# A change to a kernel

A Trainium2 kernel in Tile. Each change is traced through the code before it is run; then its result is given, and at the end why.

## The inputs

From the reference program:

~~~python
D_MODEL = 1024
BATCH = 1
SEQ = 256
DEPTH = 2
CHUNK = 64
HEAD_DIM = 128
MIX_WIDTH = D_MODEL
RET_WIDTH = MIX_WIDTH // 2
SB_WIDTH = MIX_WIDTH - RET_WIDTH
N_RET_HEADS = RET_WIDTH // HEAD_DIM
N_SB_HEADS = SB_WIDTH // HEAD_DIM
D_FF = ((8 * D_MODEL // 3 + 255) // 256) * 256
SB_BLOCK = 128
ROPE_BASE = 10000.0
EPS = 1e-6
IN_WIDTHS = (RET_WIDTH, RET_WIDTH, RET_WIDTH, RET_WIDTH, SB_WIDTH, SB_WIDTH, SB_WIDTH)
IN_WIDTH = sum(IN_WIDTHS)
IN_SPLITS = tuple(int(c) for c in np.cumsum(IN_WIDTHS)[:-1])
GRID_W = 64
CTX_LEN = 256
N_MOD = 9
D_FF_2 = int(math.ceil(8 * D_MODEL / 3 / 128)) * 128
FFN_RES = 0.5
NEG_INF = -1e30
A_WIDTH = D_MODEL // 4
A_HEADS = 4
A_HEAD_DIM = A_WIDTH // A_HEADS
CHUNK_2 = 128
B_WIDTH = D_MODEL // 2
B_HEADS = 4
B_V_DIM = B_WIDTH // B_HEADS
B_QK_DIM = B_V_DIM // 2
C_WIDTH = D_MODEL // 4
C_HEAD_DIM = 64
C_HEADS = C_WIDTH // C_HEAD_DIM
C_KV_HEADS = 2
C_GROUP = C_HEADS // C_KV_HEADS
WINDOW = 128
BLK = 128
W_UV_A = 2 * A_WIDTH
def setup_inputs(seed=0):
    out = dict(first_inputs(seed))
    for name, value in second_inputs(seed + 1).items():
        if name != "x":
            out[name + "_2"] = value
    return out
def setup_inputs(seed=0):
    import zlib
    import numpy as np
    out = dict(_drawn_inputs(seed))
    spreads = {}
    factors = {'ret_norm_g': 5.776,
     'sb_norm_g': 3.325,
     'norm2_g': 3.087,
     'final_g': 2.813,
     'norm_pre_2': 4.546,
     'norm_post_2': 5.186,
     'gmlp_v_gain_2': 25.357,
     'gmlp_b_s_2': 73.425,
     'diff_subln_2': 200.0,
     'swa_sink_2': 8.0}
    for name, (base, spread) in spreads.items():
        noise = np.random.default_rng([zlib.crc32(name.encode()), seed]).standard_normal(out[name].shape)
        drawn = base * np.exp(spread * noise) if base else spread * noise
        out[name] = __import__('jax').numpy.asarray(drawn.astype(out[name].dtype))
    for name, factor in factors.items():
        out[name] = (out[name] * factor).astype(out[name].dtype)
    return out
~~~

## The kernel

This version passes the check below. Parts that the changes do not touch are left out, as marked.

~~~python
import math
from contextlib import ExitStack
import numpy as np
import concourse.bass as bass
import concourse.tile as tile
from concourse import mybir
from concourse._compat import with_exitstack
F32 = mybir.dt.float32
F32R = mybir.dt.float32r
I32 = mybir.dt.int32
AF = mybir.ActivationFunctionType
ALU = mybir.AluOpType
AX = mybir.AxisListType
PSUM = bass.MemoryType.PSUM
P = 128
D = 1024
S = 256
KT = D // P
DEPTH = 2
DFF = 2816
NJ = DFF // P
EPS = 1e-6
NMOD = 9
IN1 = 3584
GC = 256
GW = 1024
R_SLOTS = 5
# ... lines 28 to 42 stand in the diff
C_TRI = 0
C_VALID = 128
C_NEG = 256
C_ONED = 384
# ... lines 47 to 53 left out
TABLES = (("base", N_BASE), ("rope1", N_ROPE1), ("sb1", N_SB1), ("c2", N_C2), ("dec", N_DEC))
def const_tables():
    f = np.float32
    t = {n: np.zeros((P, w), f) for n, w in TABLES}
# ... lines 58 to 64 stand in the diff
    rope1[:64, C_COS1:C_COS1 + S] = rope1[64:, C_COS1:C_COS1 + S] = np.cos(ang)
    rope1[:64, C_SIN1:C_SIN1 + S] = np.sin(ang)
    rope1[64:, C_SIN1:C_SIN1 + S] = -np.sin(ang)
    i = np.arange(P)
# ... lines 69 to 101 left out
        self.start = None
        self.hl = None
class Unit:
# ... lines 105 to 111 stand in the diff
        super().__init__()
        self.name, self.prio = name, prio
    def add(self, pe, fn, grans=(), deps=()):
        u = Unit(pe, fn, tuple(grans), tuple(deps), self)
        for g in u.grans:
            g.left += 1
        self.append(u)
        return u
def plan(streams, r_slots):
    pos = {s: 0 for s in streams}
    t = 0.0
    order, grans = [], []
# ... lines 124 to 127 left out
    while any(pos[s] < len(s) for s in streams):
        best = None
        for s in streams:
# ... lines 131 to 144 left out
            for g in u.grans:
# ... lines 146 to 153 left out
                    n_new += 1
                    start = max(start, rdy)
                else:
# ... lines 157 to 163 stand in the diff
        _, s, u, start = best
        pos[s] += 1
        for g in u.grans:
            if g.idx is None:
                g.idx = len(grans)
# ... lines 169 to 187 left out
def tile_two_blocks(ctx: ExitStack, tc, io, out):
    nc = tc.nc
    V, A, PE, G = nc.vector, nc.scalar, nc.tensor, nc.gpsimd
    ctx.enter_context(tc.manual_schedule())
    cpool = ctx.enter_context(tc.tile_pool(name="cpool", bufs=1))
    raw_p = ctx.enter_context(tc.tile_pool(name="raw_p", bufs=RAW_SLOTS))
    hl_p = ctx.enter_context(tc.tile_pool(name="hl_p", bufs=R_SLOTS))
    wk = ctx.enter_context(tc.tile_pool(name="wk", bufs=1))
    sm = ctx.enter_context(tc.tile_pool(name="sm", bufs=4))
    ps_mm = ctx.enter_context(tc.tile_pool(name="ps_mm", bufs=8, space=PSUM))
# ... lines 198 to 219 stand in the diff
        return wk.tile(shape, F32, tag="t1k", name=name, bufs=4)
    def at_ps(shape, name):
        return ps_mm.tile(shape, F32, tag="mm", name=name)
    def mm_ps(shape, name):
        return ps_mm.tile(shape, F32, tag="mm", name=name)
    def st_ps(name):
        return ps_mm.tile([P, 512], F32, tag="mm", name=name)
    WIDTH = {"m": P, "k": GC, "row": 512}
    def wsl(g, part, k, c0, n):
        w = WIDTH[g.kind]
        return g.hl[:, part, k * w + c0:k * w + c0 + n]
    def mm3(ps, lh, ll, rh, rl, first, last):
        PE.matmul(ps, lh, rh, start=first, stop=False)
        PE.matmul(ps, lh, rl, start=False, stop=False)
        PE.matmul(ps, ll, rh, start=False, stop=last)
# ... lines 235 to 244 left out
    def rsqrt_small(v):
# ... lines 246 to 249 left out
        V.tensor_single_scalar(y.bitcast(I32), v.bitcast(I32), 1, op=ALU.logical_shift_right)
# ... lines 251 to 253 left out
        for _ in range(3):
# ... lines 255 to 263 left out
    def rstd_from(ps, n, inv):
        v = sm.tile([P, 16], F32, tag="rs_v", name="rs_v")[:, :n]
        V.tensor_scalar(v, ps, inv, EPS, op0=ALU.mult, op1=ALU.add)
        return rsqrt_small(v)
    def bcast(rb, y):
# ... lines 269 to 363 stand in the diff
                y = ytile[c]
                ps = mm_ps([P, 2, S], "mm_c")
                proj(ps[:, 0, :], gg[j], y)
                proj(ps[:, 1, :], gu[j], y)
                sg = t1k([P, S], "sg")
# ... lines 369 to 371 left out
                if j == 0:
                    abox["t"] = wk.tile([P, 4, 2, S], F32R, tag=f"B{c}", name=f"a{c}")
                hl = abox["t"][:, j % 4]
                A.copy(hl[:, 0, :], a)
# ... lines 376 to 386 stand in the diff
            if j >= 2 and j % 2 == 0:
                row(j // 2 - 1)
        return row(NJ // 2 - 1)
    def load_m(ap, n):
        return [Gran(ap[:, i * P:(i + 1) * P].rearrange("(k p) n -> p k n", p=P), "m") for i in range(n)]
    def load_k(ap, n):
        return [[Gran(ap[512 * e:512 * (e + 1), i * GC:(i + 1) * GC].rearrange("(k p) n -> p k n", p=P), "k")
                 for e in range(2)] for i in range(n)]
    def load_rows(ap, n):
        return [[Gran(ap[i * GC:(i + 1) * GC, 512 * e:512 * (e + 1)].rearrange("(k p) n -> p k n", p=P), "row")
                 for e in range(2)] for i in range(n)]
    def load_mix(ap, n, kcols):
        return [load_k(ap[:, i * GC:(i + 1) * GC], 1)[0] if i in kcols else load_m(ap[:, i * GC:(i + 1) * GC], 2)
                for i in range(n)]
    sx = Stream("x", 2)
# ... lines 402 to 425 stand in the diff
        rows = t2k([P, 4, P], "rows")
        r0, r1, r2, r3 = (rows[:, i, :] for i in range(4))
        def ld(r, at, src, n):
            G.dma_start(r[at:at + n, :], src)
# ... lines 430 to 441 left out
        lp = t2k([P, DEPTH, 4, 64], "lp")
        G.dma_start(lp.rearrange("p l i d -> p (l i d)"),
                    io["diff_lambda_2"].rearrange("l i d -> (l i d)").unsqueeze(0).to_broadcast([P, DEPTH * 256]))
        G.dma_start(sinkt.rearrange("p l h -> p (l h)"),
# ... lines 446 to 453 stand in the diff
        for r, (at, m) in zip(rows, n):
# ... lines 455 to 466 stand in the diff
        sl = sm.tile([P, DEPTH, 2], F32, tag="sl", name="sl", bufs=1)
        V.tensor_reduce(sl, pr, axis=AX.X, op=ALU.add)
        el = sm.tile([P, DEPTH, 2], F32, tag="el", name="el", bufs=1)
        A.activation(el, sl, AF.Exp)
        for l in range(DEPTH):
            li = 0.8 - 0.6 * math.exp(-0.3 * l)
            V.scalar_tensor_tensor(lamt[:, l:l + 1], el[:, l, 0:1], li, el[:, l, 1:2],
# ... lines 474 to 507 stand in the diff
                    post = vecs[:, V_POST + (l * 3 + j) * 8:V_POST + (l * 3 + j) * 8 + 8]
# ... lines 509 to 523 stand in the diff
        V.tensor_sub(o[:, 1, k:k + n, :], src, o[:, 0, k:k + n, :])
    def block1_layer(l, dep):
        gw = load_mix(io["w_in"][l], IN1 // GC, (4, 5, 12, 13))
        B = {}
        def alloc1():
            kq = wk.tile([P, 2, 4, S], F32, tag="k2", name="kq")
            vg = wk.tile([P, 2, 4 * S], F32, tag="v2", name="vg1")
            skq = wk.tile([P, 2, 4, S], F32, tag="A0", name="skq")
            svo = wk.tile([P, 2, 4 * S], F32, tag="A1", name="svo")
            B["rk"], B["rq"], B["sk"], B["sq"] = kq[:, 0], kq[:, 1], skq[:, 0], skq[:, 1]
            B["rv"] = vg[:, 0].rearrange("p (b n) -> p b n", b=2)
# ... lines 535 to 541 stand in the diff
            def fn():
                ps = mm_ps([P, 2, S], "mm_c")
                for m in range(2):
                    proj(ps[:, m, :], gw[gi][m], ytile[X])
# ... lines 546 to 548 left out
                dst = B[name][:, 2 * hb:2 * hb + 2, :]
                t2 = t2k([P, 2, S], "rt")
# ... lines 551 to 557 left out
        def plain(name, gi, scale):
            def fn():
                ps = mm_ps([P, 2, S], "mm_c")
                for m in range(2):
                    proj(ps[:, m, :], gw[gi][m], ytile[X])
                hb = gi % 2
                dst = B[name][:, 2 * hb:2 * hb + 2, :]
                if name == "rg":
                    A.activation(dst, ps, AF.Silu)
                elif scale != 1.0:
                    A.mul(dst, ps, scale)
                else:
                    A.copy(dst, ps)
            return fn
        def tokm(name, gi):
            def fn():
                ps = mm_ps([P, 2, GC], "mm_c")
                proj_t(ps, gw[gi], ytile[X])
                hb = gi % 2
                A.copy(B[name][:, :, hb * GC:(hb + 1) * GC], ps)
            return fn
        order = [(rope("rk", 2), 2, "rk0"), (rope("rq", 0), 0, "rq0"), (tokm("rv", 4), 4, "rv0"),
                 (rope("rk", 3), 3, "rk1"), (rope("rq", 1), 1, "rq1"), (tokm("rv", 5), 5, "rv1"),
                 (plain("sk", 10, 1.0), 10, "sk0"), (plain("sq", 8, 128 ** -0.5), 8, "sq0"),
                 (tokm("sv", 12), 12, "sv0"), (plain("sk", 11, 1.0), 11, "sk1"),
                 (plain("sq", 9, 128 ** -0.5), 9, "sq1"), (tokm("sv", 13), 13, "sv1"),
# ... lines 584 to 589 stand in the diff
            PE.matmul(ps[:, P:S], v[:, 1, h * P:(h + 1) * P], w[:, S:S + P], start=False, stop=True)
        def scores(ps, k, q, h):
            PE.matmul(ps[:, 0:S], k[:, h, 0:P], q[:, h, :], start=True, stop=True)
            PE.matmul(ps[:, S:S + P], k[:, h, P:S], q[:, h, P:S], start=True, stop=True)
# ... lines 594 to 615 left out
        def head_stats(src, name):
            def f():
                ps = st_ps("st_h")
                for h in range(4):
                    for b in range(2):
                        PE.matmul(ps[:, 2 * h + b:2 * h + b + 1], B[src][:, h, b * P:(b + 1) * P], onec[:, 0:1],
                                  start=True, stop=True)
                B[name] = rstd_from(ps[:, :8], 8, 1.0 / P)
            return f
        sbu = []
        for h in range(4):
# ... lines 627 to 633 stand in the diff
                A.activation(e, e, AF.Exp, scale=-1.0)
                A.activation(e, e, AF.Ln, bias=1.0)
                sp = t2k([P, 384], "sp")
# ... lines 637 to 660 left out
        def rapply():
            otile[X] = wk.tile([P, 2, KT, S], F32R, tag="y0", name="o0")
            for hb in range(2):
                rb = st_ps("st_rb")
# ... lines 665 to 673 left out
        def sapply():
            for hb in range(2):
                rb = st_ps("st_rb")
# ... lines 677 to 690 left out
        usa = sat.add(8 * MM4 / 2, sapply, deps=[(us, 1800.0)])
        go = load_rows(io["w_out"][l], 4)
        for i in range(4):
            dep = [(ura, 2500.0)] if i == 0 else ([(usa, 2500.0)] if i == 2 else ())
# ... lines 695 to 724 stand in the diff
        nk = 4 if c == X else 2
        n = nk * P
        n0 = nk - 2
        half = slice(S, 2 * S) if c == X else slice(0, S)
        ev = {}
# ... lines 730 to 748 left out
        def step(name, fn, g, deps=(), after=None):
# ... lines 750 to 766 left out
        def roped(name, gi, dst_of, scale, nop, deps=()):
            box = {}
            def fn():
                if name == "kb0":
                    alloc()
                ps = colps(gi)
                t = dst_of() if c == H else t2k([P, 2, S], "kr")
                if scale == 1.0:
                    A.copy(t, ps)
                else:
                    A.mul(t, ps, scale)
                box["t"] = t
# ... lines 779 to 782 left out
            def fn():
                ps = mm_ps([P, 2, GC], "mm_c")
                proj_t(ps, gw[7 + i], ytile[c])
                A.copy(K2["v"][:, n0:n0 + 2, i * GC:(i + 1) * GC], ps)
# ... lines 787 to 789 left out
            def fn():
                ps = colps(9)
                t = t2k([P, 2, S], "kcr")
                A.copy(t, ps)
                box["t"] = t
            def after():
                t = box["t"]
                ps = at_ps([P, 512], "at_t")
# ... lines 798 to 806 left out
            def fn():
                ps = mm_ps([P, 2, GC], "mm_c")
                proj_t(ps, gw[1], ytile[c])
                vf = B["gv"]
                A.activation(vf, ps, AF.Gelu_apprx_tanh)
                v = vf.rearrange("p b n -> p (b n)").rearrange("p (a d) -> p a d", d=64)
                q = t2k([P, 8, 64], "t2")
                V.tensor_mul(q, v, v)
                ss = sm.tile([P, 8], F32, tag="gss", name="gss", bufs=2)
                V.tensor_reduce(ss, q, axis=AX.X, op=ALU.add)
                r = rstd_from(ss, 8, 1.0 / 64)
                V.tensor_mul(v, v, r.unsqueeze(2).to_broadcast([P, 8, 64]))
                V.tensor_mul(vf, vf, K2["vg"].unsqueeze(1).to_broadcast([P, 2, GC]))
            step("v", fn, gw[1])
        def uvu():
            def fn():
                A.activation(B["gu"], colps(0), AF.Gelu_apprx_tanh)
# ... lines 824 to 832 left out
        if c == H or l == DEPTH - 1:
# ... lines 834 to 851 left out
            late.append(lambda: main.add(4 * MM, wst))
        uvv()
        roped("qb0", 2, lambda: B["q"][:, 0:2, :], 0.125, 1)
        uvu()
# ... lines 856 to 863 stand in the diff
                V.scalar_tensor_tensor(m, extra, -1.0, m, op0=ALU.mult, op1=ALU.min)
            s = sm.tile([P, 1], F32, tag="s", name="s", bufs=8)
            A.activation(p[:, :n], ps[:, :n], AF.Exp, bias=m, accum_out=s)
            if extra is not None:
                e = sm.tile([P, 1], F32, tag="e", name="e", bufs=8)
                A.activation(e, extra, AF.Exp, bias=m)
                return p, (s, e)
            return p, (s, None)
# ... lines 872 to 878 left out
        def transpose_w(w, wt, b):
            ps = at_ps([P, 4, P], "at_t")
            for j in range(nk):
                PE.transpose(ps[:, j, :], w[:, j * P:(j + 1) * P], ident)
            A.copy(wt[:, :nk, b * P:(b + 1) * P], ps[:, :nk, :])
        items = []
# ... lines 885 to 895 stand in the diff
                    V.scalar_tensor_tensor(r1, r1, -1.0, lamt[:, l:l + 1], op0=ALU.mult, op1=ALU.mult)
                    V.tensor_scalar_mul(p1[:, :n], p1[:, :n], r1)
                    V.scalar_tensor_tensor(p0[:, :n], p0[:, :n], r0, p1[:, :n], op0=ALU.mult, op1=ALU.add)
                    B["w"] = B.get("w", []) + [p0]
                def trp(h=h, b=b):
                    if b == 0:
                        B["wt", h] = wk.tile([P, 4, S], F32, tag="wt", name="wt", bufs=2)
# ... lines 903 to 921 left out
        for v in range(2):
            for g in range(2):
                for b in range(2):
                    hh = v * 2 + g
                    def sc(v=v, g=g, b=b, hh=hh):
                        ps = at_ps([P, 512], "at_s")
                        PE.matmul(ps[:, :n], B["qc"][v * 64:v * 64 + 64, g, b * P:(b + 1) * P],
# ... lines 929 to 935 stand in the diff
                        B["w"] = B["w"] + [p]
                    def trp(hh=hh, b=b):
                        if b == 0:
                            B["wtc", hh] = wk.tile([P, 4, S], F32, tag="wt", name="wtc", bufs=2)
# ... lines 940 to 948 left out
                    items.append((MM4 * n / 256, sc, d, (tr, trp), (avc, [], None) if b == 1 else None))
        scu = []
        extra = list(kvdeps)
        def add_sc(i):
            scu.append(sat.add(items[i][0], items[i][1], deps=items[i][2] + extra))
        for i in range(DIST):
            add_sc(i)
        post = []
        last = None
        for i in range(len(items)):
            tv = sat.add(0, items[i][3][0], deps=[(scu[i], 1500.0)])
            if i + DIST < len(items):
                add_sc(i + DIST)
            tu = sat.add(nk * MM, items[i][3][1], deps=[(tv, 1500.0)])
            todo, post = post, []
            for f in todo:
                last = f()
# ... lines 966 to 973 left out
        while post:
            todo, post = post, []
            for f in todo:
                last = f()
        def gm():
# ... lines 979 to 987 left out
            V.tensor_mul(tf, tf, B["gu"])
# ... lines 989 to 993 left out
        def bapply():
            for hb in range(2):
                rb = st_ps("st_rb")
                bcast(rb, B["brs"][:, 4 * hb:4 * hb + 4])
                V.scalar_tensor_tensor(B["bo"][:, 2 * hb:2 * hb + 2, :], B["bo"][:, 2 * hb:2 * hb + 2, :],
                                       subg[:, l:l + 1], rb.rearrange("p (j n) -> p j n", j=2),
                                       op0=ALU.mult, op1=ALU.mult)
# ... lines 1001 to 1007 stand in the diff
              load_rows(io["ffn_w_down_2"][l, 0], 11))
        gw = load_mix(io["w_in_2"][l], 10, (1, 7, 8))
        qcw = io["w_in_2"][l][:, 4 * GC:5 * GC].rearrange("(k p) (v g d) -> p k v g d", p=P, v=2, g=2)
        gw[4] = [Gran([qcw[:, :, v, g, :] for v in range(2)], "m") for g in range(2)]
        go = load_rows(io["w_out_2"][l], 4)
        f1 = (load_m(io["ffn_w_gate_2"][l, 1], NJ), load_m(io["ffn_w_up_2"][l, 1], NJ),
# ... lines 1014 to 1025 stand in the diff
                    continue
            for n_, i in enumerate((0, 3, 1, 2)):
# ... lines 1028 to 1049 stand in the diff
    NP = 2
    PW = GW // NP
    def emit_dma():
        while st["dma"] < len(grans) and st["dma"] - RAW_SLOTS < st["piece"] // NP:
            g = grans[st["dma"]]
            r = raw_p.tile([P, GW], F32, tag="raw", name="raw")
# ... lines 1056 to 1077 left out
    first = True
# ... lines 1079 to 1105 left out
    arrays, io = {}, {}
# ... lines 1107 to 1110 left out
        io[name] = nc.dram_tensor(f"in_{name}_dram", a.shape, _mybir.dt.from_np(a.dtype), kind="ExternalInput").ap()
# ... lines 1112 to 1116 left out
~~~

## The check

Each version is built for the chip and then run in the instruction-level simulator with its race detector on. The run must end, and the outputs must be finite and agree with the reference within bounds. A version can fail by a data race, a semaphore race, a deadlock, NaN or inf, wrong values, a read of memory that it has not written, or a refusal by the build. The simulator fills memory that was never written with NaN and refuses most reads of bytes that still belong to an earlier tile. Tile gives a tile its slot at its first write; tiles of one tag take their slots in the order in which the code first writes them, while other ready work may be reordered; a deadlock over slots is found when the kernel is built.

## Change 1, to the kernel above

~~~diff
--- before.py
+++ after.py
@@ -28,15 +28,13 @@
 RAW_SLOTS = 3
 LOOK = 12000.0
 DIST = 2
-P_BUFS = 5
-MOD_T0 = (15e3, 700e3)
-MOD_DT = (15e3, 16e3)
 MM = 112.0
+MM5 = 215.0
+XMODE = "ps"
 MM4 = 432.0
 C_ID = 0
 C_ONE = 128
-C_SEL = 256
-N_BASE = 258
+N_BASE = 256
 C_COS1 = 0
 C_SIN1 = 256
 N_ROPE1 = 512
@@ -58,7 +56,6 @@
     base, rope1, sb1, c2, dec = (t[n] for n, _ in TABLES)
     base[:, C_ID:C_ID + P] = np.eye(P, dtype=f)
     base[:, C_ONE:C_ONE + P] = 1.0
-    base[0:4, C_SEL:C_SEL + 2] = np.array([[1, 0], [0, 1], [1, 0], [0, 1]], f)
     pos = np.arange(S, dtype=f)
     inv = (f(1.0) / (f(10000.0) ** (np.arange(0, 128, 2, dtype=f) / f(128)))).astype(f)
     ang = (pos[None, :] * inv[:, None]).astype(f)
@@ -105,7 +102,6 @@
     def __init__(self, pe, fn, grans, deps, stream):
         self.pe, self.fn, self.grans, self.deps, self.stream = pe, fn, grans, deps, stream
         self.start = self.end = None
-        self.pace = None
 class Stream(list):
     __hash__ = object.__hash__
     def __init__(self, name, prio):
@@ -157,7 +153,7 @@
                     start = max(start, gready[g.idx])
             if not ok:
                 continue
-            key = (start, -1 if u.pace is not None and t >= u.pace else s.prio)
+            key = (start, s.prio)
             if best is None or key < best[0]:
                 best = (key, s, u, start)
         assert best is not None, [(s.name, pos[s], len(s)) for s in streams]
@@ -198,22 +194,24 @@
     cst = cpool.tile([P, N_BASE], F32, name="cst")
     ident = cst[:, C_ID:C_ID + 128]
     onec = cst[:, C_ONE:C_ONE + 128]
-    res = [wk.tile([P, KT, S], F32, name=f"res{c}") for c in range(2)]
+    dr = ctx.enter_context(tc.tile_pool(name="dr", bufs=1, space=bass.MemoryType.DRAM))
+    res = [wk.tile([P, 2, D], F32, name=f"res{c}") for c in range(2)]
     X, H = 0, 1
     vecs = cpool.tile([P, 320], F32, name="vecs")
     V_N1, V_N2, V_FIN, V_RET, V_SB, V_SUB = 0, 16, 32, 40, 48, 56
     V_C, V_PRE, V_POST, V_BM = 58, 74, 122, 170
-    s4 = cpool.tile([P, KT, 4], F32R, name="s4")
+    sc = cpool.tile([P, 2, KT], F32, name="sc")
     modt = [cpool.tile([P, 72, 2], F32, name=f"modt{l}") for l in range(DEPTH)]
     gain = [[cpool.tile([P, 3, KT], F32, name=f"gain{l}{c}") for c in range(2)] for l in range(DEPTH)]
-    coef = [[cpool.tile([P, 3, KT], F32, name=f"coef{l}{c}") for c in range(2)] for l in range(DEPTH)]
+    coefd = [dr.tile([48, P], F32, name=f"coefd{l}") for l in range(DEPTH)]
     lamt = cpool.tile([P, DEPTH], F32, name="lamt")
     sinkt = cpool.tile([P, DEPTH, 4], F32, name="sinkt")
     subg = cpool.tile([P, DEPTH], F32, name="subg")
     ytile = [None, None]
     otile = [None, None]
     fo = [None, None]
-    acc = [None, None]
+    ssq = [None, None]
+    ctab = [None, None]
     def t2k(shape, name):
         return wk.tile(shape, F32, tag="t2k", name=name, bufs=4)
     def t1k(shape, name):
@@ -269,95 +267,107 @@
         for j in range(y.shape[1]):
             PE.matmul(rb[:, j * P:(j + 1) * P], y[:, j:j + 1].to_broadcast([P, P]), ident,
                       start=True, stop=True)
-    def sq_piece(c, i, src):
-        if i == 0:
-            acc[c] = wk.tile([P, 512], F32, tag=f"acc{c}", name=f"acc{c}")
-            A.activation(acc[c], src, AF.Square)
-            return lambda: None
-        q = t2k([P, 512], "sq")
-        A.activation(q, src, AF.Square)
-        def add():
-            V.tensor_add(acc[c], acc[c], q)
-            if i == 3:
-                V.tensor_add(acc[c][:, :S], acc[c][:, :S], acc[c][:, S:])
-        return add
-    def stat_units(st, c, deps, apply):
+    def sq_piece(c, b, e, src):
+        if b == 0 and e == 0:
+            ssq[c] = sm.tile([P, 2, 2], F32, tag=f"ssq{c}", name="ssq", bufs=2)
+        A.activation(t2k([P, 512], "sq"), src, AF.Square, accum_out=ssq[c][:, b, e:e + 1])
+    def rpiece(c, b, e):
+        return res[c][:, b, e * 512:(e + 1) * 512]
+    def rstd_tok(c):
+        v = sm.tile([P, 16], F32, tag="rs_v", name="rs_v")[:, :2]
+        V.tensor_add(v, ssq[c][:, :, 0], ssq[c][:, :, 1])
+        V.tensor_scalar(v, v, 1.0 / D, EPS, op0=ALU.mult, op1=ALU.add)
+        return rsqrt_small(v)
+    def pre_units(st, c, gain_of, shift_of, deps):
         box = {}
-        def stat():
-            ps = st_ps("st_s")
-            for b in range(2):
-                PE.matmul(ps[:, b:b + 1], acc[c][:, b * P:(b + 1) * P], onec[:, 0:1],
-                          start=True, stop=True)
-            box["y"] = rstd_from(ps[:, 0:2], 2, 1.0 / D)
-        u = st.add(2 * MM4 / 2, stat, deps=deps)
-        def ap():
-            rb = st_ps("st_rb")
-            bcast(rb, box["y"])
-            apply(rb[:, :S])
-        return st.add(MM4, ap, deps=[(u, 1600.0)])
-    def pre_apply(c, gain_of, shift_of):
-        def f(rb):
-            y = wk.tile([P, 2, KT, S], F32R, tag=f"y{c}", name=f"y{c}")
-            ytile[c] = y
-            def low(k, t):
-                if shift_of is None:
-                    V.tensor_sub(y[:, 1, k, :], t, y[:, 0, k, :])
-                else:
-                    V.scalar_tensor_tensor(y[:, 1, k, :], t, shift_of(k), y[:, 0, k, :],
-                                           op0=ALU.add, op1=ALU.subtract)
-            before = None
-            for k in range(KT):
-                t = t1k([P, S], "t")
-                V.scalar_tensor_tensor(t, res[c][:, k, :], gain_of(k), rb, op0=ALU.mult, op1=ALU.mult)
-                if shift_of is None:
-                    A.copy(y[:, 0, k, :], t)
-                else:
-                    A.activation(y[:, 0, k, :], t, AF.Identity, bias=shift_of(k))
-                if before is not None:
-                    low(*before)
-                before = (k, t)
-            low(*before)
-        return f
-    def post_apply(c, coef_of):
-        def f(rb):
-            add = lambda: None
-            for i in range(4):
-                t = t2k([P, 512], "t2")
+        def head():
+            r = rstd_tok(c)
+            z = wk.tile([P, 2, D], F32, tag=f"A{c}", name=f"z{c}")
+            for e in range(2):
+                for b in range(2):
+                    V.tensor_scalar_mul(z[:, b, e * 512:(e + 1) * 512], rpiece(c, b, e), r[:, b:b + 1])
+            box["z"] = z
+        u = st.add(0, head, deps=deps)
+        def tr(i):
+            def fn():
+                if i == 0:
+                    ytile[c] = wk.tile([P, 2, KT, S], F32R, tag=f"y{c}", name=f"y{c}")
+                y, z = ytile[c], box["z"]
+                ps = mm_ps([P, 2, S], "mm_y")
                 for j in range(2):
                     k = 2 * i + j
-                    V.scalar_tensor_tensor(t[:, j * S:(j + 1) * S], fo[c][:, k, :], coef_of(k), rb,
+                    for b in range(2):
+                        PE.transpose(ps[:, j, b * P:(b + 1) * P], z[:, b, k * P:(k + 1) * P], ident)
+                for j in range(2):
+                    k = 2 * i + j
+                    if shift_of is None:
+                        A.activation(y[:, 0, k, :], ps[:, j, :], AF.Copy, scale=gain_of(k))
+                        V.scalar_tensor_tensor(y[:, 1, k, :], ps[:, j, :], gain_of(k), y[:, 0, k, :],
+                                               op0=ALU.mult, op1=ALU.subtract)
+                    else:
+                        A.activation(y[:, 0, k, :], ps[:, j, :], AF.Identity, bias=shift_of(k), scale=gain_of(k))
+                        t = t1k([P, S], "t")
+                        V.scalar_tensor_tensor(t, ps[:, j, :], gain_of(k), y[:, 0, k, :],
+                                               op0=ALU.mult, op1=ALU.subtract)
+                        V.tensor_scalar_add(y[:, 1, k, :], t, shift_of(k))
+            return fn
+        d = [(u, 3000.0)]
+        for i in range(4):
+            u = st.add(4 * MM, tr(i), deps=d)
+            d = ()
+        return u
+    def post_units(st, c, deps):
+        def fn():
+            r = rstd_tok(c)
+            for b in range(2):
+                for e in range(2):
+                    t = t2k([P, 512], "t2")
+                    V.scalar_tensor_tensor(t, fo[c][b][e], r[:, b:b + 1], ctab[c][:, e * 512:(e + 1) * 512],
                                            op0=ALU.mult, op1=ALU.mult)
-                r = res[c][:, 2 * i:2 * i + 2, :].rearrange("p a n -> p (a n)")
-                V.tensor_add(r, r, t)
-                add()
-                add = sq_piece(c, i, r)
-            add()
-        return f
-    def row_units(st, c, gp, src_of, first, last, direct, deps):
-        out_u = []
-        for i in range(4):
-            def fn(i=i):
-                if first and i == 0 and not direct:
-                    fo[c] = wk.tile([P, KT, S], F32, tag=f"A{c}", name=f"fo{c}")
-                ps = mm_ps([P, 2, S], "mm_r")
-                for m in range(2):
-                    for k in range(2):
-                        xh, xl = src_of(k)
-                        c0 = (2 * (i % 2) + m) * P
-                        mm3(ps[:, m, :], wsl(gp[i // 2], 0, k, c0, P), wsl(gp[i // 2], 1, k, c0, P),
-                            xh, xl, k == 0, k == 1)
-                dst = (res[c] if direct else fo[c])[:, 2 * i:2 * i + 2, :]
-                if first and not direct:
-                    A.copy(dst, ps)
+                    V.tensor_add(rpiece(c, b, e), rpiece(c, b, e), t)
+                    sq_piece(c, b, e, rpiece(c, b, e))
+        return st.add(0, fn, deps=deps)
+    def coef_unit(st, l, c, j):
+        def fn():
+            ctab[c] = wk.tile([P, D], F32, tag=f"coef{c}", name=f"coef{c}")
+            r = (c * 3 + j) * 8
+            G.dma_start(ctab[c], coefd[l][r:r + 8, :].rearrange("k p -> (k p)").unsqueeze(0).to_broadcast([P, D]))
+        st.add(0, fn, deps=[(mod_done[l], 3000.0)])
+    def row_units(st, c, gp, src_of, first, last, mode, deps):
+        u = None
+        order = ((0, 0), (0, 1), (1, 0), (1, 1)) if last else ((0, 0), (1, 0), (0, 1), (1, 1))
+        for n_, (b, e) in enumerate(order):
+            def fn(b=b, e=e, n_=n_):
+                if first and n_ == 0:
+                    if mode == "sb":
+                        t = wk.tile([P, 2, D], F32, tag=f"A{c}", name=f"fo{c}")
+                        fo[c] = [[t[:, x, y * 512:(y + 1) * 512] for y in range(2)] for x in range(2)]
+                    else:
+                        fo[c] = [[None, None], [None, None]]
+                if mode == "sb":
+                    ps = mm_ps([P, 512], "mm_r")
                 else:
-                    V.tensor_add(dst, dst, ps)
+                    if first:
+                        fo[c][b][e] = mm_ps([P, 512], "mm_f")
+                    ps = fo[c][b][e]
+                op, cl = (True, True) if mode == "sb" else (first, last)
+                for k in range(2):
+                    xh, xl = (t[:, b * P:(b + 1) * P] for t in src_of(k))
+                    mm3(ps, xh, xl, wsl(gp[e], 0, k, 0, 512), wsl(gp[e], 1, k, 0, 512),
+                        op and k == 0, cl and k == 1)
+                if mode == "sb":
+                    if first:
+                        A.copy(fo[c][b][e], ps)
+                    else:
+                        V.tensor_add(fo[c][b][e], fo[c][b][e], ps)
+                elif mode == "res" and last:
+                    V.tensor_add(rpiece(c, b, e), rpiece(c, b, e), ps)
                 if last:
-                    sq_piece(c, i, dst.rearrange("p a n -> p (a n)"))()
-            out_u.append(st.add(12 * MM, fn, grans=[gp[i // 2]], deps=deps if i == 0 else ()))
-        return out_u[-1]
-    def ffn(st, c, gg, gu, gd, direct, dep):
+                    sq_piece(c, b, e, rpiece(c, b, e) if mode == "res" else fo[c][b][e])
+            u = st.add(6 * MM5, fn, grans=[gp[e]], deps=deps if n_ == 0 else ())
+        return u
+    def ffn(st, c, gg, gu, gd, mode, dep, pace):
         abox = {}
-        last_u = None
         cols = {}
         def col(j):
             def fn():
@@ -376,11 +386,12 @@
                 V.tensor_sub(hl[:, 1, :], a, hl[:, 0, :])
                 abox[j] = hl
             cols[j] = st.add(48 * MM, fn, grans=[gg[j], gu[j]], deps=[dep] if j == 0 else ())
+            pace.append(cols[j])
         def row(s):
             def src(k):
                 t = abox[2 * s + k]
                 return t[:, 0, :], t[:, 1, :]
-            return row_units(st, c, gd[s], src, s == 0, s == NJ // 2 - 1, direct,
+            return row_units(st, c, gd[s], src, s == 0, s == NJ // 2 - 1, mode,
                              [(cols[2 * s + 1], 2200.0)])
         for j in range(NJ):
             col(j)
@@ -402,24 +413,13 @@
     sh = Stream("h", 0)
     sat = Stream("att", 1)
     smod = Stream("mod", 5)
-    def to_feat(c, t):
-        for i in range(4):
-            ps = at_ps([P, 512], "at_t")
-            for j in range(2):
-                for b in range(2):
-                    k = 2 * i + j
-                    PE.transpose(ps[:, j * S + b * P:j * S + (b + 1) * P], t[:, b, k * P:(k + 1) * P], ident)
-            A.copy(res[c][:, 2 * i:2 * i + 2, :].rearrange("p a n -> p (a n)"), ps)
-            if c == X:
-                sq_piece(c, i, res[c][:, 2 * i:2 * i + 2, :].rearrange("p a n -> p (a n)"))()
     tok = {}
     T1 = {}
+    pace0, pace1 = [], []
     def start0():
         nc.sync.dma_start(cst, io["tab_base"])
-        t = wk.tile([P, 2, 2, D], F32, tag="y1", name="tok")
-        for c, src in ((X, io["x"][0]), (H, io["ctx_2"][0])):
-            tok[c] = t[:, c]
-            nc.sync.dma_start(tok[c], src.rearrange("(b p) d -> p b d", p=P))
+        for b in range(2):
+            nc.sync.dma_start(res[X][:, b, :], io["x"][0, b * P:(b + 1) * P, :])
         for n, tag in (("rope1", "kc"), ("sb1", "vc"), ("dec", "B1")):
             T1[n] = wk.tile([P, dict(TABLES)[n]], F32, tag=tag, name="tab_" + n)
             G.dma_start(T1[n], io["tab_" + n])
@@ -446,8 +446,11 @@
                     io["swa_sink_2"].rearrange("l h -> (l h)").unsqueeze(0).to_broadcast([P, DEPTH * 4]))
         tok["rows"] = [r0, r1, r2, r3]
         tok["lp"] = lp
+        nc.sync.dma_start(res[H], io["ctx_2"][0].rearrange("(b p) d -> p b d", p=P))
     def start1():
-        to_feat(X, tok[X])
+        for b in range(2):
+            for e in range(2):
+                sq_piece(X, b, e, rpiece(X, b, e))
         rows = tok["rows"]
         ps = at_ps([P, 512], "at_v")
         n = [(0, 74), (74, 96), (170, 72), (242, 72)]
@@ -455,12 +458,7 @@
             PE.transpose(ps[:, at:at + m], r[:m, :], ident[:m, :m])
         A.copy(vecs[:, :314], ps[:, :314])
     def start2():
-        to_feat(H, tok[H])
-        sc = sm.tile([P, 2, KT], F32, tag="sc", name="sc", bufs=1)
         A.activation(sc.rearrange("p c k -> p (c k)"), vecs[:, V_C:V_C + 16], AF.Silu)
-        for c in range(2):
-            V.tensor_copy(s4[:, :, c], sc[:, c, :])
-            V.tensor_sub(s4[:, :, 2 + c], sc[:, c, :], s4[:, :, c])
         lp = tok["lp"]
         pr = t1k([P, DEPTH, 2, 64], "pr")
         V.tensor_mul(pr, lp[:, :, 0:4:2, :], lp[:, :, 1:4:2, :])
@@ -474,34 +472,55 @@
                                    op0=ALU.add, op1=ALU.subtract)
             V.tensor_scalar_mul(subg[:, l:l + 1], vecs[:, V_SUB + l:V_SUB + l + 1], 1.0 - li)
     sx.add(0, start0)
-    u_s1 = sx.add(20 * MM, start1)
-    u_s2 = sx.add(16 * MM, start2)
-    mod_done = []
-    for l in range(DEPTH):
-        gm = load_k(io["w_mod_2"][l], 36)
-        for i in range(36):
-            mbox = {}
-            def fn(l=l, i=i, g=gm[i], mbox=mbox):
-                ps = mm_ps([P, 512], "mm_m")
-                for k in range(KT):
-                    for part in range(2):
-                        PE.matmul(ps[0:4, :GC], s4[:, k, :], wsl(g[k // 4], part, k % 4, 0, GC),
-                                  start=(k == 0 and part == 0), stop=(k == KT - 1 and part == 1))
-                t = sm.tile([4, GC], F32, tag="mo", name="mo", bufs=2)
-                V.tensor_copy(t, ps[0:4, :GC])
-                mbox["t"] = t
-            u = smod.add(16 * MM, fn, grans=gm[i], deps=[(u_s2 if l == 0 else mod_done[0], 3000.0)])
-            u.pace = MOD_T0[l] + i * MOD_DT[l]
-            def fn2(l=l, i=i, mbox=mbox):
+    u_s1 = sx.add(4 * MM, start1)
+    u_s2 = sx.add(0, start2)
+    mod_done = [Unit(0, None, (), (), smod) for _ in range(DEPTH)]
+    def mod_units(l, after, pace):
+        wm = io["w_mod_2"][l]
+        M = {"raw": {}}
+        def load(g):
+            if g >= 72:
+                return
+            i, k = divmod(g, 8)
+            if l == 0:
+                if g == 0:
+                    M["big"] = wk.tile([P, 4, D], F32, tag="y1", name="modbuf")
+                r = M["big"][:, g % 2, :]
+            else:
+                r = wk.tile([P, D], F32, tag="wt", name="modraw", bufs=2)
+            M["raw"][g] = r
+            G.dma_start(r, wm[k * P:(k + 1) * P, i * D:(i + 1) * D])
+        def part(g):
+            i, k = divmod(g, 8)
+            def fn():
+                if g == 0:
+                    load(0)
+                    load(1)
+                if k == 0:
+                    M["acc"] = ([M["big"][:, 2 + c, :] for c in range(2)] if l == 0 else
+                                [wk.tile([P, D], F32, tag="p", name="modacc", bufs=3) for c in range(2)])
+                r = M["raw"].pop(g)
+                for c in range(2):
+                    if k == 0:
+                        V.tensor_scalar_mul(M["acc"][c], r, sc[:, c, k:k + 1])
+                    else:
+                        V.scalar_tensor_tensor(M["acc"][c], r, sc[:, c, k:k + 1], M["acc"][c],
+                                               op0=ALU.mult, op1=ALU.add)
+                load(g + 2)
+            return fn
+        def total(i):
+            def fn():
                 ps = st_ps("st_m")
-                for j in range(2):
-                    PE.matmul(ps[:, 2 * j:2 * j + 2], mbox["t"][:, j * P:(j + 1) * P], cst[0:4, C_SEL:C_SEL + 2],
-                              start=True, stop=True)
-                bm = vecs[:, V_BM + 72 * l + 2 * i:V_BM + 72 * l + 2 * i + 2]
-                V.tensor_add(modt[l][:, 2 * i:2 * i + 2, :], ps[:, :4].rearrange("p (j c) -> p j c", c=2),
-                             bm.unsqueeze(2).to_broadcast([P, 2, 2]))
-            smod.add(2 * 60.0, fn2, deps=[(u, 2500.0)])
-        def fin(l=l):
+                for c in range(2):
+                    for j in range(8):
+                        PE.matmul(ps[:, c * 8 + j:c * 8 + j + 1], M["acc"][c][:, j * P:(j + 1) * P], onec[:, 0:1],
+                                  start=True, stop=True)
+                bm = vecs[:, V_BM + 72 * l + 8 * i:V_BM + 72 * l + 8 * i + 8]
+                V.tensor_add(modt[l][:, 8 * i:8 * i + 8, :].rearrange("p k c -> p c k"),
+                             ps[:, :16].rearrange("p (c k) -> p c k", c=2), bm.unsqueeze(1).to_broadcast([P, 2, 8]))
+            return fn
+        def fin():
+            cf = sm.tile([P, 2, 3, KT], F32, tag="cf", name="cf", bufs=1)
             for c in range(2):
                 for j in range(3):
                     pre = vecs[:, V_PRE + (l * 3 + j) * 8:V_PRE + (l * 3 + j) * 8 + 8]
@@ -509,15 +528,25 @@
                     i1, i2 = (3 * j + 1) * 8, (3 * j + 2) * 8
                     V.scalar_tensor_tensor(gain[l][c][:, j, :], modt[l][:, i1:i1 + 8, c], 1.0, pre,
                                            op0=ALU.add, op1=ALU.mult)
-                    V.scalar_tensor_tensor(coef[l][c][:, j, :], modt[l][:, i2:i2 + 8, c],
+                    V.scalar_tensor_tensor(cf[:, c, j, :], modt[l][:, i2:i2 + 8, c],
                                            0.5 if j != 1 else 1.0, post, op0=ALU.mult, op1=ALU.mult)
-        mod_done.append(smod.add(0, fin))
+            ps = st_ps("st_c")
+            PE.transpose(ps[0:48, :P], cf.rearrange("p c j k -> p (c j k)"), ident)
+            t = t1k([P, S], "cft")
+            A.copy(t[0:48, :P], ps[0:48, :P])
+            G.dma_start(coefd[l], t[0:48, :P])
+        for g in range(72):
+            u = smod.add(0, part(g), deps=[(pace[g * len(pace) // 72], 0.0)] + after)
+            if g % 8 == 7:
+                smod.add(8 * MM4, total(g // 8), deps=[(u, 2500.0)])
+        d = mod_done[l]
+        d.fn = fin
+        d.pe = 2 * MM
+        smod.append(d)
     def mgain(l, c, j):
         return lambda k: gain[l][c][:, j, k:k + 1]
     def mshift(l, c, j):
         return lambda k: modt[l][:, 24 * j + k, c:c + 1]
-    def mcoef(l, c, j):
-        return lambda k: coef[l][c][:, j, k:k + 1]
     def split_o(c, k, n, src):
         o = otile[c]
         A.copy(o[:, 0, k:k + n, :], src)
@@ -535,7 +564,7 @@
             B["rg"] = vg[:, 1].rearrange("p (h n) -> p h n", h=4)
             B["sv"] = svo[:, 0].rearrange("p (b n) -> p b n", b=2)
             B["ro"] = B["so"] = svo[:, 1].rearrange("p (h n) -> p h n", h=4)
-        u = stat_units(sx, X, dep, pre_apply(X, lambda k: vecs[:, V_N1 + 8 * l + k:V_N1 + 8 * l + k + 1], None))
+        u = pre_units(sx, X, lambda k: vecs[:, V_N1 + 8 * l + k:V_N1 + 8 * l + k + 1], None, dep)
         first = [(u, 2500.0)]
         ev = {}
         def rope(name, gi):
@@ -584,6 +613,7 @@
                  (plain("rg", 6, 1.0), 6, "rg0"), (plain("rg", 7, 1.0), 7, "rg1")]
         for fn, gi, nm in order:
             ev[nm] = sx.add(48 * MM, fn, grans=gw[gi], deps=first)
+            pace0.append(ev[nm])
             first = ()
         def av(ps, v, h, w):
             PE.matmul(ps[:, :S], v[:, 0, h * P:(h + 1) * P], w[:, 0:S], start=True, stop=False)
@@ -627,7 +657,9 @@
             def s1(h=h):
                 ps = at_ps([P, 512], "at_z")
                 scores(ps, B["sk"], B["sq"], h)
-                z = wk.tile([P, 384], F32, tag="p", name="z", bufs=P_BUFS)
+                if h % 2 == 0:
+                    B["zz"] = wk.tile([P, 2, 384], F32, tag="p", name="z", bufs=3)
+                z = B["zz"][:, h % 2, :]
                 e = t2k([P, 384], "e")
                 A.copy(z, ps[:, :384])
                 A.activation(e, ps[:, :384], AF.Abs)
@@ -695,30 +727,37 @@
             def src(k, i=i):
                 o = otile[X]
                 return o[:, 0, 2 * i + k, :], o[:, 1, 2 * i + k, :]
-            u = row_units(sx, X, go[i], src, i == 0, i == 3, True, dep)
-        u = stat_units(sx, X, [(u, 2200.0)],
-                       pre_apply(X, lambda k: vecs[:, V_N2 + 8 * l + k:V_N2 + 8 * l + k + 1], None))
+            u = row_units(sx, X, go[i], src, i == 0, i == 3, "res", dep)
+        u = pre_units(sx, X, lambda k: vecs[:, V_N2 + 8 * l + k:V_N2 + 8 * l + k + 1], None, [(u, 1000.0)])
+        if l == DEPTH - 1:
+            def fg():
+                ctab[X] = wk.tile([P, D], F32, tag="coef0", name="fing")
+                G.dma_start(ctab[X], io["final_g"].unsqueeze(0).to_broadcast([P, D]))
+            sx.add(0, fg)
         u = ffn(sx, X, load_m(io["w_gate"][l], NJ), load_m(io["w_up"][l], NJ),
-                load_rows(io["w_down"][l], 11), True, (u, 2500.0))
-        return [(u, 2200.0)], usa
-    dep = [(u_s1, 3000.0)]
+                load_rows(io["w_down"][l], 11), "res", (u, 1500.0), pace0)
+        return [(u, 1000.0)], usa
+    dep = [(u_s1, 0.0)]
     for l in range(DEPTH):
         dep, usa1 = block1_layer(l, dep)
-    def fin_apply(rb):
-        for k in range(KT):
-            V.scalar_tensor_tensor(res[X][:, k, :], res[X][:, k, :], vecs[:, V_FIN + k:V_FIN + k + 1], rb,
-                                   op0=ALU.mult, op1=ALU.mult)
-        for i in range(4):
-            sq_piece(X, i, res[X][:, 2 * i:2 * i + 2, :].rearrange("p a n -> p (a n)"))()
-    u_fin = stat_units(sx, X, dep, fin_apply)
+    def fin_norm():
+        r = rstd_tok(X)
+        for b in range(2):
+            for e in range(2):
+                V.scalar_tensor_tensor(rpiece(X, b, e), rpiece(X, b, e), r[:, b:b + 1],
+                                       ctab[X][:, e * 512:(e + 1) * 512], op0=ALU.mult, op1=ALU.mult)
+                sq_piece(X, b, e, rpiece(X, b, e))
+    u_fin = sx.add(0, fin_norm, deps=dep)
+    mod_units(0, [(u_s2, 0.0)], pace0[:62])
     K2 = {}
     C2 = {}
     def open2():
-        for i in range(4):
-            sq_piece(H, i, res[H][:, 2 * i:2 * i + 2, :].rearrange("p a n -> p (a n)"))()
+        for b in range(2):
+            for e in range(2):
+                sq_piece(H, b, e, rpiece(H, b, e))
         C2["t"] = wk.tile([P, N_C2], F32, tag="c2", name="tab_c2")
         G.dma_start(C2["t"], io["tab_c2"])
-    u_open = sh.add(0, open2, deps=[(usa1, 0.0)])
+    u_open = sh.add(0, open2, deps=[(usa1, 0.0), (mod_done[0], 1000.0)])
     ORDER = [5, 6, 7, 8, 9, 2, 3, 4, 1, 0]
     def attn2(l, c, main, gw, kv_only, dep, kvdeps):
         B = {}
@@ -856,8 +895,9 @@
         roped("qb1", 3, lambda: B["q"][:, 2:4, :], 0.125, 1)
         roped("qc", 4, lambda: B["qc"], 0.125, 1)
         flush()
-        def soft(ps, extra=None):
-            p = wk.tile([P, 512], F32, tag="p", name="p", bufs=P_BUFS)
+        def ptile():
+            return wk.tile([P, 2, 512], F32, tag="p", name="p", bufs=3)
+        def soft(p, ps, extra=None):
             m = sm.tile([P, 1], F32, tag="m", name="m", bufs=8)
             V.tensor_reduce(m, ps[:, :n], axis=AX.X, op=ALU.max, negate=True)
             if extra is not None:
@@ -885,11 +925,12 @@
         for h in range(4):
             for b in range(2):
                 def sc(h=h, b=b):
+                    pt = ptile()
                     for m in range(2):
                         ps = at_ps([P, 512], "at_s")
                         PE.matmul(ps[:, :n], B["q"][m * 64:m * 64 + 64, h, b * P:(b + 1) * P],
                                   K2["k"][m * 64:m * 64 + 64, h, 0:n], start=True, stop=True)
-                        B["p", h, b, m] = soft(ps)
+                        B["p", h, b, m] = soft(pt[:, m, :], ps)
                 def tr(h=h, b=b):
                     (p0, s0), (p1, s1) = B["p", h, b, 0], B["p", h, b, 1]
                     r0, r1 = recip(s0), recip(s1)
@@ -929,7 +970,7 @@
                                   K2["kc"][v * 64:v * 64 + 64, 0:n], start=True, stop=True)
                         if c == X:
                             V.tensor_add(ps[:, S:2 * S], ps[:, S:2 * S], C2["t"][:, C_BAND + b * S:C_BAND + (b + 1) * S])
-                        B["pc", hh, b] = soft(ps, sinkt[:, l, hh:hh + 1])
+                        B["pc", hh, b] = soft(ptile()[:, 0, :], ps, sinkt[:, l, hh:hh + 1])
                     def tr(hh=hh, b=b):
                         p, se = B["pc", hh, b]
                         V.tensor_scalar_mul(p[:, :n], p[:, :n], recip(se))
@@ -1001,7 +1042,8 @@
                 split_o(c, 2 + 2 * hb, 2, B["bo"][:, 2 * hb:2 * hb + 2, :])
         uba = sat.add(8 * MM4 / 2, bapply, deps=[(ug, 3500.0)])
         return {0: (ug, 2500.0), 3: (ug, 3500.0), 1: (uba, 2500.0), 2: (uba, 2500.0)}, ev
-    cur = {X: [(u_fin, 9000.0)], H: [(u_open, 3500.0)]}
+    cur = {X: [(u_fin, 4500.0)], H: [(u_open, 3000.0)]}
+    hpace, att_end = [[], []], {}
     for l in range(DEPTH):
         last = l == DEPTH - 1
         f0 = (load_m(io["ffn_w_gate_2"][l, 0], NJ), load_m(io["ffn_w_up_2"][l, 0], NJ),
@@ -1014,12 +1056,17 @@
               load_rows(io["ffn_w_down_2"][l, 1], 11))
         hev = None
         for c, main in ((H, sh), (X, sx)):
-            u = stat_units(main, c, cur[c] + [(mod_done[l], 1500.0)], pre_apply(c, mgain(l, c, 0), mshift(l, c, 0)))
-            u = ffn(main, c, *f0, False, (u, 2500.0))
-            u = stat_units(main, c, [(u, 2200.0)], post_apply(c, mcoef(l, c, 0)))
-            u = stat_units(main, c, [(u, 7000.0)], pre_apply(c, mgain(l, c, 1), mshift(l, c, 1)))
+            mode = "sb" if c == H else XMODE
+            junk = []
+            u = pre_units(main, c, mgain(l, c, 0), mshift(l, c, 0), cur[c] + [(mod_done[l], 1500.0)])
+            coef_unit(main, l, c, 0)
+            u = ffn(main, c, *f0, mode, (u, 1500.0), hpace[0] if c == H and l == 0 else junk)
+            u = post_units(main, c, [(u, 1000.0)])
+            u = pre_units(main, c, mgain(l, c, 1), mshift(l, c, 1), [(u, 5500.0)])
             kvdeps = [] if c == H else [(hev[k], 1500.0) for k in ("kb0", "kb1", "kcvc", "vb1")]
-            od, ev = attn2(l, c, main, gw, last and c == H, (u, 2500.0), kvdeps)
+            if not (last and c == H):
+                coef_unit(main, l, c, 1)
+            od, ev = attn2(l, c, main, gw, last and c == H, (u, 1500.0), kvdeps)
             if c == H:
                 hev = ev
                 if last:
@@ -1028,22 +1075,25 @@
                 def src(k, i=i, c=c):
                     o = otile[c]
                     return o[:, 0, 2 * i + k, :], o[:, 1, 2 * i + k, :]
-                u = row_units(main, c, go[i], src, n_ == 0, n_ == 3, False, [od[i]])
-            u = stat_units(main, c, [(u, 2200.0)], post_apply(c, mcoef(l, c, 1)))
-            u = stat_units(main, c, [(u, 7000.0)], pre_apply(c, mgain(l, c, 2), mshift(l, c, 2)))
-            u = ffn(main, c, *f1, False, (u, 2500.0))
-            u = stat_units(main, c, [(u, 2200.0)], post_apply(c, mcoef(l, c, 2)))
-            cur[c] = [(u, 7000.0)]
+                u = row_units(main, c, go[i], src, n_ == 0, n_ == 3, mode, [od[i]])
+            att_end[l, c] = od[1][0]
+            u = post_units(main, c, [(u, 1000.0)])
+            u = pre_units(main, c, mgain(l, c, 2), mshift(l, c, 2), [(u, 5500.0)])
+            coef_unit(main, l, c, 2)
+            u = ffn(main, c, *f1, "ps" if last else mode, (u, 1500.0), hpace[1] if c == H and l == 0 else junk)
+            u = post_units(main, c, [(u, 1000.0)])
+            cur[c] = [(u, 5500.0)]
+        if l == 0:
+            n0 = 32
+            mod_units(1, [(mod_done[0], 0.0)], [hpace[0][g * 21 // n0] for g in range(n0)]
+                      + [hpace[1][g * 21 // (72 - n0)] for g in range(72 - n0)])
+            for u in smod:
+                if any(d in hpace[1] for d, _ in u.deps):
+                    u.deps += ((att_end[0, X], 0.0),)
     def finish():
-        o = wk.tile([P, 2, D], F32, tag="k2", name="outt")
         for b in range(2):
-            for i in range(2):
-                ps = at_ps([P, 512], "at_f")
-                for j in range(4):
-                    PE.transpose(ps[:, j * P:(j + 1) * P], res[X][:, 4 * i + j, b * P:(b + 1) * P], ident)
-                A.copy(o[:, b, i * 512:(i + 1) * 512], ps)
-            nc.sync.dma_start(out[0, b * P:(b + 1) * P, :], o[:, b, :])
-    sx.add(16 * MM, finish, deps=cur[X])
+            nc.sync.dma_start(out[0, b * P:(b + 1) * P, :], res[X][:, b, :])
+    sx.add(0, finish, deps=cur[X])
     order, grans = plan([sx, sat, sh, smod], R_SLOTS)
     st = {"dma": 0, "piece": 0}
     raws = {}
~~~

### Trace

1. The diff, hunk by hunk.
- Constants: `P_BUFS`, `C_SEL` and the pace constants go; `MM5` and `XMODE = "ps"` arrive; `N_BASE` becomes 256.
- `Unit.pace` goes, and the plan key becomes `(start, s.prio)`.
- `res` becomes token-major `[P, 2, D]`. New names are DRAM `coefd`, `ssq` and `ctab`; `sc` moves to `cpool`.
- `stat_units` and the apply functions become `pre_units` (`z` in tag `A{c}`, PE transposes into `y{c}`), `post_units` and `coef_unit` (tag `coef{c}`).
- `row_units` writes `[P, 512]` banks in modes "sb", "res" and "ps".
- `ffn` collects its columns in `pace`.
- `start0/1/2` load `res` directly.
- The modulation moves from PE to V: `mod_units`, with tag `y1` for l=0, and tags `wt` (bufs=2) and `p` (bufs=3) for l=1.
- Block 1's `z` becomes a pair tile in tag `p`; attention gets `ptile()` `[P, 2, 512]`, bufs=3.
- The main loop adds `hpace`, `att_end` and a second `mod_units` call. `finish` stores `res` directly.

2. `row_units` shapes. `src_of(k)` gives two `[P, S]` slices, cut to 128 tokens as lhsT. `wsl(gp[e], 0, k, 0, 512)` is `g.hl[:, 0, k*512 : k*512+512]`, features by 512 columns. The output is `[128, 512]` fp32, 2 KiB, one bank. For a granule pair k=0,1 the rows are 128k of a 256-row slab, which matches `load_rows`.

3. Does the long accumulation in "ps"/"res" lose bits? `start` is `op and k == 0`, with `op = first`, so only the first matmul of each of the four banks starts. The Trainium skill's PSUM page says such a start clears the bits of the whole bank in the quadrants written. Each held tile fills its own bank, so other groups' starts fall in other banks. No loss here.

4. Can held banks exhaust tag `mm`, bufs=8? X holds four from the first row unit to the last reader. H has mode "sb" at l=0, and at l=1 H leaves the loop at `if last:` before `f1`. So four stay held at most and four remain for short tiles of one or two banks per unit. That is tight but workable on the printed lines.

5. `pre_units` arithmetic. `z = res * r` with a per-token scalar, then transposes into `ps[:, j, b*P:(b+1)*P]` for k = 2i+j. High part is gain·z + shift, low part is gain·z − high + shift. In both branches V has one PSUM input and one SBUF input, which is legal. `ssq` is filled by four `accum_out` writes: (0,0), (0,1), (1,0), (1,1). In every order (0,0) comes first, so the tile exists. Values hold.

6. `post_units` with "ps": `fo[c][b][e]` is in PSUM and `ctab[c]` in SBUF. `coef_unit` writes `ctab` from rows `(c*3+j)*8 .. +8` of `coefd[l]`. The `fin` transpose puts `(c j k)` on 48 rows, so c=1, j=2 gives row 40..47. The indices agree, and `mod_done[l]` orders the emission.

7. Modulation l=0. `big` is 4·1024·4 = 16 KiB in tag `y1`, the same size as a `[P, 2, KT, S]` `y1`. Parts 0 and 1 use raw rows 0 and 1, the accumulators rows 2 and 3. `load(g + 2)` overwrites row g%2 after its two V readers are emitted. At g=70, `load(72)` returns. `total(i)` sums partitions against `onec[:, 0:1]` into 16 columns, and `modt[:, 8i+j, c]` matches `mshift`'s `24*j + k`. H's `y1` comes after `mod_done[0]`. This half is in order.

8. Modulation l=1. Raw tiles: `r = wk.tile([P, D], F32, tag="wt", name="modraw", bufs=2)`. Part 0 issues loads 0 and 1. Part g reads raw g and then issues `load(g + 2)`. So after part g, up to part 69, raws g+1 and g+2 are live: both `wt` slots. After part 31, the live ones are raw 32 (written by part 30's call) and raw 33 (written by part 31's call).

9. Pacing of l=1. `n0 = 32`. Parts 0..31 depend on `hpace[0][g * 21 // 32]`, H's first ffn columns at l=0: part 30 on column 19, part 31 on column 20. Parts 32..71 depend on `hpace[1]`, starting with column 0 of H's second ffn. The loop `if any(d in hpace[1] for d, _ in u.deps)` then adds `(att_end[0, X], 0.0)` to each of these 40 parts. `att_end[l, c] = od[1][0]` is `uba` of X at l=0, the `bapply` at the end of X's attention.

10. Accumulators in tag `p`. At part 31 the accumulators of i=3 are finished, and `total(3)` follows with a 2500 ns margin, ahead of H's attention, which still waits for column 21, the last rows, `post_units` and `pre_units`. So the `p` slots are released and the split at 32, a multiple of 8, keeps them out of attention. Does the same split release `wt`? No: `load(g + 2)` has no stop at 32, only `if g >= 72: return`.

11. Who needs `wt` between parts 31 and 32? H's and X's attention at l=0. Their `trp` does `B["wt", h] = wk.tile([P, 4, S], F32, tag="wt", name="wt", bufs=2)`, and `transpose_w` writes it with `A.copy(wt[:, :nk, ...], ps[:, :nk, :])`. `wtc` uses the same tag. Both slots hold raws 32 and 33, whose only readers are the V instructions of parts 32 and 33.

12. Could parts 30 and 31 be emitted after the attention, so that no raw is pending? They have `pe` 0 and become ready with columns 19 and 20 of H's first ffn. The plan takes the smallest `start` first, and the H attention sits behind column 21 and the row, post and pre units of the same `sh` stream. Four `total` units of 8·432 ns spread over 22 columns of 48·112 ns do not delay `smod` that far. The loads are therefore emitted first.

13. Could part 32 run earlier by reordering? Part 32 has k=0, so it first writes `modacc` in tag `p`, after all attention `p` tiles of l=0 in code order. Those stop at three slots: a `p` tile is released only after its transpose, and the transposes run out of PSUM slots or wait behind the blocked `A.copy` into `wt`. Also `manual_schedule()` keeps the emitted order. The cycle is: `wt` write → slot of raw 32 → V read in part 32 → attention of H and X at l=0 → that `wt` write.

14. Remaining places. `finish` stores `res[X]` after the last `post_units`. `fing` shares tag `coef0` but is consumed by `fin_norm` before block 2's `coef_unit`. The SBUF total cannot be formed from the printed lines, and the body of `plan` is partly left out, so nothing is concluded from either.

15. Weighing. The arithmetic and the PSUM accumulation trace clean. The `wt` prefetch across the pause is certain on the planned order: two of two slots are held by tiles whose readers are made to wait for the attention that needs a slot. This would be found when slots are assigned at build, before any value is computed. The forecast is a deadlock.

Verdict before the run: it deadlocks (chance of passing: 5 in 100).

### Result

The version deadlocked.

~~~text
DeadlockException: Deadlock detected!
Tile raw_12484 (needed by I-12485, InstDMACopy from kernel.py::1109) is waiting for a slot of tag 'raw' (without tag= or offset=, a tile's tag is its name) of pool 'raw_p' (bufs=3); all of that tag's slots are held by raw_12182, raw_12189, raw_12269.
Tile p_12415 (needed by I-12421, InstActivation from kernel.py::906) is waiting for a slot of tag 'p' (without tag= or offset=, a tile's tag is its name) of pool 'wk' (bufs=3); all of that tag's slots are held by modacc_11567, modacc_11568, p_12385.
If the tiles on a line above must be live at the same time, raise bufs= for their tag or give some of them another tag.
  line 1163, in kernel: with _tile.TileContext(nc) as tc:
~~~

## Trying a fix

Tag `p` has three slots: `modacc_11567` and `modacc_11568`, the two l=1 accumulators, hold two, and `p_12385` the third, so the write of `p_12415` cannot start. With DIST = 2 a second score unit precedes the first item's transpose. The accumulators are likely those of i=3: parts 0 to 31 wait only for `hpace[0]` columns. Nothing makes H's attention at l=0 wait for part 31 or `total(3)`; `smod` has prio 5 and loses ties, so step 10's margin is no guarantee. The `raw` wait looks secondary. `n0 = 32` sets this off and also leaves raws 32 and 33 in `wt` across the pause. A repair must keep both tags free of modulation until both l=0 attentions are emitted; stopping the prefetch alone leaves `p` exposed.

~~~diff
--- before.py
+++ after.py
@@ -1085,5 +1085,5 @@
             cur[c] = [(u, 5500.0)]
         if l == 0:
-            n0 = 32
+            n0 = 0
             mod_units(1, [(mod_done[0], 0.0)], [hpace[0][g * 21 // n0] for g in range(n0)]
                       + [hpace[1][g * 21 // (72 - n0)] for g in range(72 - n0)])
~~~

With `n0 = 0` all 72 parts depend on `hpace[1]` and so receive `att_end[0, X]`. The `sat` stream has then emitted every l=0 user of `p` and `wt`, and X's l=1 attention follows `mod_done[1]`. The empty first list never divides by zero, and no tile grows. The risks are PSUM pressure beside X's four held banks in the second ffn, and a fault in left-out code that the early stop hid. Chance of passing: 80 in 100.

The patched version passed the check.

The pass confirms that keeping layer 1's modulation out of both l=0 attentions closes the deadlock; the patched version was not run on a chip. It cures the fault but adds more order than needed. Parts 0 to 31 also wait for X's attention, giving up their overlap with H's first ffn. On the printed lines a `total(3)` ordered before H's scores, with the prefetch stopped at the pause, would keep it. So the try's "must keep both tags free of modulation until both l=0 attentions are emitted" is too strict: modulation may use the tags earlier if their last readers come before the attention's first writes. That the pair was i=3's rests partly on left-out lines of `plan`; the run does not settle it.

## Why change 1 failed

A tag's live holders and the tiles that a second stream opens before its first release must fit in `bufs`, unless the holders' last readers do not wait behind that stream's writes; a dependency that puts those readers first guarantees this, a priority or a time estimate in the planner does not. Until its `total(i)`, a modulation group of layer 1 keeps two of three slots; attention opens three `ptile()` tiles before its first transpose unit. Before the change modulation took no slot of `p`: it ran on PE with its own SBUF tag `mo`, and `p` had `P_BUFS = 5`.

On a chip. The build stops while the instructions are being ordered, so no program exists and nothing reaches a chip.

The trace in hindsight. The verdict was right, but by a wrong cause: steps 10 to 13 blame `wt`, while the message names `p`, held by a `modacc` pair. Step 10, "So the `p` slots are released", is false, since that pair was still live. Step 12, "The loads are therefore emitted first", has no support: 4·8·432 ns against 22·48·112 ns is sound arithmetic, but no dependency guarantees the order, priority 5 loses ties, and the body of `plan` is partly omitted. Step 11's "Both slots hold raws 32 and 33" rests on step 12. Step 15's "certain" `wt` cycle is not what the build reported. It was not run on its own: the patched version removes the pause, and with it any prefetch held across attention. Steps 2, 3 and 5 to 7 hold.

To carry over. When a background stream takes slots of a tag that another stream needs, find the dependency that puts its last reader before that other stream's first write. A time estimate or a priority in the planner is no such dependency. Without one, or the opposite one that puts the other stream's last reader before the background stream's first write (as `att_end[0, X]` does in the patched version), the code can be counted safe for that tag in every order that the planner may emit if the most tiles that the background stream holds at the same time plus the most that the other stream holds at the same time fit in `bufs`; otherwise the emitted order itself must be checked.
